# A change to a kernel

A Trainium2 kernel in Tile. Each change is traced through the code before it is run; then its result is given, and at the end why.

## The reference

~~~python
import jax, jax.numpy as jnp
from jax import lax
import numpy as np
D_MODEL = 1024
BATCH = 1
SEQ = 1024
DEPTH = 2
CHUNK = 64
N_A_LAYERS = DEPTH // 2
N_B_LAYERS = DEPTH - N_A_LAYERS
GMLP_BLOCK = 128
GMLP_WIDTH = D_MODEL
GMLP_GROUPS = 8
GMLP_GROUP_DIM = GMLP_WIDTH // GMLP_GROUPS
N_HEADS = 16
HEAD_DIM = D_MODEL // N_HEADS
LEFT_CHUNKS = 8
BAND = (LEFT_CHUNKS + 1) * CHUNK
PAD = LEFT_CHUNKS * CHUNK
REL_CLIP = 128
REL_SIZE = 2 * REL_CLIP + 1
D_FF = ((8 * D_MODEL // 3 + 127) // 128) * 128
CONV_WIDTH = 3
EPS = 1e-6
NEG_INF = -1e30
kernel_name = "hybrid_gmlp_chunkattn_yoco_convffn"
def rmsnorm(x, g):
    xf = x.astype(jnp.float32)
    y = xf * lax.rsqrt(jnp.mean(xf * xf, axis=-1, keepdims=True) + EPS)
    return (y * g.astype(jnp.float32)).astype(x.dtype)
def gmlp_mixer(h, w_in, v_norm_g, w_s, b_s, w_out):
    B, S, _ = h.shape
    z = jax.nn.gelu(h @ w_in)
    u, v = jnp.split(z, 2, axis=-1)
    v = rmsnorm(v, v_norm_g)
    pos_chunk = jnp.arange(GMLP_BLOCK) // CHUNK
    mask = pos_chunk[:, None] >= pos_chunk[None, :]
    w = jnp.where(mask[None], w_s, 0)
    v = v.reshape(B, S // GMLP_BLOCK, GMLP_BLOCK, GMLP_GROUPS, GMLP_GROUP_DIM)
    s = jnp.einsum('gij,bnjgc->bnigc', w, v) + b_s.T[None, None, :, :, None]
    out = u * s.reshape(B, S, GMLP_WIDTH)
    return out @ w_out
def chunk_attention(h, k, v, w_q, rel_bias, w_o):
    B, S, _ = h.shape
    nc = S // CHUNK
    scale = HEAD_DIM ** -0.5
    q = (h @ w_q).reshape(B, nc, CHUNK, N_HEADS, HEAD_DIM) * scale
    qc = jnp.moveaxis(q, 1, 0)
    kp = jnp.pad(k, ((0, 0), (PAD, 0), (0, 0), (0, 0)))
    vp = jnp.pad(v, ((0, 0), (PAD, 0), (0, 0), (0, 0)))
    qi = jnp.arange(CHUNK)[:, None]
    kj = jnp.arange(BAND)[None, :]
    rel_idx = jnp.clip(qi - kj + PAD, -REL_CLIP, REL_CLIP) + REL_CLIP
    bias = rel_bias[:, rel_idx].astype(jnp.float32)
    def one_chunk(args):
        c, qb = args
        start = c * CHUNK
        kb = lax.dynamic_slice_in_dim(kp, start, BAND, axis=1)
        vb = lax.dynamic_slice_in_dim(vp, start, BAND, axis=1)
        sc = jnp.einsum('bqhd,bkhd->bhqk', qb, kb).astype(jnp.float32) + bias
        valid = (start - PAD + jnp.arange(BAND)) >= 0
        sc = jnp.where(valid[None, None, None, :], sc, NEG_INF)
        p = jax.nn.softmax(sc, axis=-1).astype(vb.dtype)
        return jnp.einsum('bhqk,bkhd->bqhd', p, vb)
    o = lax.map(one_chunk, (jnp.arange(nc), qc))
    o = jnp.moveaxis(o, 0, 1).reshape(B, S, N_HEADS * HEAD_DIM)
    return o @ w_o
def conv_ffn(h, w_in, conv_w, conv_b, w_down):
    a = h @ w_in
    C = a.shape[-1]
    a = lax.conv_general_dilated(
        a, conv_w[:, None, :].astype(a.dtype), window_strides=(1,),
        padding=[(CONV_WIDTH - 1, 0)], dimension_numbers=('NWC', 'WIO', 'NWC'),
        feature_group_count=C) + conv_b
    up, gate = jnp.split(a, 2, axis=-1)
    return (jax.nn.silu(gate) * up) @ w_down
def setup_inputs(seed: int = 0) -> dict:
    key = jax.random.key(seed)
    ks = jax.random.split(key, 20)
    nrm = lambda k, shape, s: jax.random.normal(k, shape, jnp.float32) * s
    gain = lambda k, shape: 1.0 + nrm(k, shape, 0.02)
    HD = N_HEADS * HEAD_DIM
    return {
        "x": nrm(ks[0], (BATCH, SEQ, D_MODEL), 1.0),
        "a_norm_g": gain(ks[1], (N_A_LAYERS, D_MODEL)),
        "a_w_in": nrm(ks[2], (N_A_LAYERS, D_MODEL, 2 * GMLP_WIDTH), D_MODEL ** -0.5),
        "a_v_norm_g": gain(ks[3], (N_A_LAYERS, GMLP_WIDTH)),
        "a_w_s": nrm(ks[4], (N_A_LAYERS, GMLP_GROUPS, GMLP_BLOCK, GMLP_BLOCK), GMLP_BLOCK ** -0.5),
        "a_b_s": 1.0 + nrm(ks[5], (N_A_LAYERS, GMLP_GROUPS, GMLP_BLOCK), 0.01),
        "a_w_out": nrm(ks[6], (N_A_LAYERS, GMLP_WIDTH, D_MODEL), GMLP_WIDTH ** -0.5),
        "kv_norm_g": gain(ks[7], (D_MODEL,)),
        "w_kv": nrm(ks[8], (D_MODEL, 2 * HD), D_MODEL ** -0.5),
        "b_norm_g": gain(ks[9], (N_B_LAYERS, D_MODEL)),
        "b_w_q": nrm(ks[10], (N_B_LAYERS, D_MODEL, HD), D_MODEL ** -0.5),
        "b_rel_bias": nrm(ks[11], (N_B_LAYERS, N_HEADS, REL_SIZE), 0.5),
        "b_w_o": nrm(ks[12], (N_B_LAYERS, HD, D_MODEL), HD ** -0.5),
        "f_norm_g": gain(ks[13], (DEPTH, D_MODEL)),
        "f_w_in": nrm(ks[14], (DEPTH, D_MODEL, 2 * D_FF), D_MODEL ** -0.5),
        "f_conv_w": nrm(ks[15], (DEPTH, CONV_WIDTH, 2 * D_FF), CONV_WIDTH ** -0.5),
        "f_conv_b": nrm(ks[16], (DEPTH, 2 * D_FF), 0.01),
        "f_w_down": nrm(ks[17], (DEPTH, D_FF, D_MODEL), D_FF ** -0.5),
        "final_norm_g": gain(ks[18], (D_MODEL,)),
    }
def reference(x, a_norm_g, a_w_in, a_v_norm_g, a_w_s, a_b_s, a_w_out,
              kv_norm_g, w_kv, b_norm_g, b_w_q, b_rel_bias, b_w_o,
              f_norm_g, f_w_in, f_conv_w, f_conv_b, f_w_down, final_norm_g):
    B, S, _ = x.shape
    h = x
    k_shared = v_shared = None
    for l in range(DEPTH):
        if l < N_A_LAYERS:
            h = h + gmlp_mixer(rmsnorm(h, a_norm_g[l]), a_w_in[l], a_v_norm_g[l],
                               a_w_s[l], a_b_s[l], a_w_out[l])
        else:
            if l == N_A_LAYERS:
                kv = rmsnorm(h, kv_norm_g) @ w_kv
                k_shared, v_shared = jnp.split(kv, 2, axis=-1)
                k_shared = k_shared.reshape(B, S, N_HEADS, HEAD_DIM)
                v_shared = v_shared.reshape(B, S, N_HEADS, HEAD_DIM)
            j = l - N_A_LAYERS
            h = h + chunk_attention(rmsnorm(h, b_norm_g[j]), k_shared, v_shared,
                                    b_w_q[j], b_rel_bias[j], b_w_o[j])
        h = h + conv_ffn(rmsnorm(h, f_norm_g[l]), f_w_in[l], f_conv_w[l],
                         f_conv_b[l], f_w_down[l])
    return rmsnorm(h, final_norm_g)
_drawn_inputs = setup_inputs
def setup_inputs(seed=0):
    import zlib
    import numpy as np
    out = dict(_drawn_inputs(seed))
    spreads = {}
    factors = {'a_norm_g': 2.825,
     'a_v_norm_g': 6.2,
     'a_b_s': 8.0,
     'kv_norm_g': 8.0,
     'b_norm_g': 8.0,
     'f_norm_g': 3.267,
     'f_conv_b': 6.822,
     'final_norm_g': 8.412,
     'b_rel_bias': 3.492}
    for name, (base, spread) in spreads.items():
        noise = np.random.default_rng([zlib.crc32(name.encode()), seed]).standard_normal(out[name].shape)
        drawn = base * np.exp(spread * noise) if base else spread * noise
        out[name] = __import__('jax').numpy.asarray(drawn.astype(out[name].dtype))
    for name, factor in factors.items():
        out[name] = (out[name] * factor).astype(out[name].dtype)
    return out
~~~

## The kernel

This version passes the check below. Parts that the changes do not touch are left out, as marked.

~~~python
from contextlib import ExitStack
from itertools import chain, cycle
import numpy as np
import concourse.bass as bass
import concourse.tile as tile
from concourse import mybir
from concourse._compat import with_exitstack
F32 = mybir.dt.float32
F32R = mybir.dt.float32r
AF = mybir.ActivationFunctionType
ALU = mybir.AluOpType
AX = mybir.AxisListType
PSUM = bass.MemoryType.PSUM
DRAM = bass.MemoryType.DRAM
P = 128
T = 1024
D = 1024
H = 512
KD = D // P
NB = T // P
FF = 2816
# ... lines 22 to 28 stand in the diff
C_AG, C_VG, C_KVG, C_BG, C_FG = 0, 8, 16, 24, 32
C_CW = 48
C_CB = C_CW + 2 * 3 * 2 * NF
C_B256 = C_CB + 2 * 2 * NF
C_N = C_B256 + NH
def f32(ap):
    return ap.bitcast(F32)
@with_exitstack
def trunk(ctx: ExitStack, tc: tile.TileContext, x, a_win, a_wv, a_wst, a_bs, a_wout, w_kv, w_q, w_o,
          f_win, f_wdown, bias, cst, consts, fgain, out):
    nc = tc.nc
    V, S, G = nc.vector, nc.scalar, nc.gpsimd
    ctx.enter_context(tc.manual_schedule(engines={mybir.EngineType.PE}))
    clock, pending, inside = [0.0], [], [False]
    behind = {}
# ... lines 44 to 51 left out
    def put_off(us, fn):
        pending.append((clock[0] + us, len(pending), fn))
        pending.sort(key=lambda e: e[0])
# ... lines 55 to 57 left out
    cp = ctx.enter_context(tc.tile_pool(name="cp", bufs=1))
    yp = ctx.enter_context(tc.tile_pool(name="yp", bufs=16))
    wp = ctx.enter_context(tc.tile_pool(name="wp", bufs=4))
    dp = ctx.enter_context(tc.tile_pool(name="dp", bufs=1, space=DRAM))
    psum = {}
    def open_psum(n, bufs, small=4):
# ... lines 64 to 66 left out
    def open_small(bufs=4):
# ... lines 68 to 90 left out
    cc = cp.tile([P, C_N], F32, name="cc")
# ... lines 92 to 100 left out
    def col(c):
        return cc[:, c:c + 1]
    def split(hi, lo, src, eng=V):
        behind[S] = S.copy(hi, src)
        return eng.tensor_tensor(lo, src, f32(hi), op=ALU.subtract)
# ... lines 106 to 112 left out
    def load_w(src, gain=None, pool=None, new=None, lo=None, raw=None, at=None):
# ... lines 114 to 125 left out
        return tuple(Halves(t) for t in zip(*ws))
    def proj(ps, w, xs):
        for _ in products(ps, w, xs, range(KD), KD - 1):
            pass
    def products(ps, w, xs, ks, last, first=0):
# ... lines 131 to 145 left out
    halves = [slice(0, H), slice(H, T)]
# ... lines 147 to 150 left out
        behind[G] = G.tensor_tensor(r[:, :n], v[:, :n], mhalf[:, :n], op=ALU.pow)
        return r
    def spread(r, pool, eng=None):
# ... lines 154 to 170 left out
    def square_sum(acc, h, m, pool, cs=slice(0, H), apart=False, eng=(2,)):
        if m < 2:
            acc.append(pool.tile([P, H], F32, tag="acc", name="acc", bufs=accs[0]))
# ... lines 174 to 178 left out
        if m == KD - 1 and apart:
            acc.append(sq)
            return
        a = acc[0 if m == KD - 1 else m % 2][:, cs]
        (G if m in eng else V).tensor_tensor(a, a, sq, op=ALU.add)
        if m == KD - 2 and not (apart and cs.start):
            V.tensor_tensor(a, a, acc[1][:, cs], op=ALU.add)
    def rstd_rows(acc, pool, then, cs=slice(0, H)):
        pt = psS("pm")
        sums = [acc[0][:, cs], *([acc[1][:, cs]] if len(acc) > 2 and cs.start else []), *acc[2:]]
        n = (cs.stop - cs.start) // P
        for k, a in enumerate(sums):
            for i in range(n):
                nc.tensor.matmul(pt[:, i:i + 1], a[:, i * P:(i + 1) * P], ones[:, 0:1], start=k == i == 0,
                                 stop=k == len(sums) - 1, skip_group_check=True)
# ... lines 194 to 206 left out
    def norm(h, acc, t, X):
        def scale(r):
            bc = spread(r, npl, S)
            def tile_k(k):
                y = h[k][:, halves[t]]
                V.tensor_tensor(y, y, bc, op=ALU.mult)
                X[f"B{1 + k // 4}{1 + t}"][k % 4] = b = new_y()
                split(*b, y, V if k % 2 else G)
            def sums(k):
                (y11, y12), (y21, y22) = [[h[i][:, hs] for hs in halves] for i in (k, k + 4)]
                V.tensor_tensor(y11, y12, y11, op=ALU.subtract)
                V.tensor_tensor(y12, y22, y12, op=ALU.subtract)
                V.tensor_tensor(y22, y22, y11, op=ALU.subtract)
                G.tensor_tensor(y21, y21, y22, op=ALU.subtract)
            for i in range(KD):
# ... lines 222 to 228 stand in the diff
    tpool, late = {}, []
    def new_x():
        return {n: [None] * 4 for n in ("B12", *RIGHT.values())}
    def new_t():
        return tuple(tpool["p"].tile([P, H], F32R, tag=n, name=n) for n in ("th", "tl"))
    def norm_first(h, acc, gain, X, waits=(4.0, 6.0), lo=None):
        def scale(r):
            bc = spread(r, npl)
            def tile_k(k):
                y = h[k][:, halves[0]]
                V.scalar_tensor_tensor(y, y, col(gain + k), bc, op0=ALU.mult, op1=ALU.mult)
                X["B21" if k >= 4 else "B11"][k % 4] = b = new_y()
                split(*b, y, lo or (V if k % 2 else G))
            for k in range(KD):
                put_off(0.9 * k, lambda k=k: tile_k(k))
        put_off(waits[0], lambda: rstd_rows(acc, npl, lambda r: put_off(waits[1], lambda: scale(r))))
    def norm_second(h, acc, gain, X, wait=3.6):
        def scale(r):
            bc = spread(r, npl, S)
            def ys_of(k):
                return [[h[i][:, hs] for hs in halves] for i in (k, k + 4)]
            def part(n, k, new, y, eng=V):
                X[n][k] = b = new()
                split(*b, y, eng)
            def row(work, parts):
                for k, fn in enumerate(work):
                    fn(k)
# ... lines 256 to 258 left out
            def scaled(k):
                y = h[k][:, halves[1]]
                V.scalar_tensor_tensor(y, y, col(gain + k), bc, op0=ALU.mult, op1=ALU.mult)
            def t1(k):
                (y11, y12), _ = ys_of(k)
                V.tensor_tensor(y11, y12, y11, op=ALU.subtract)
            def t2(k):
# ... lines 266 to 268 left out
                (V if k == 3 else G).tensor_tensor(y21, y21, y22, op=ALU.subtract)
# ... lines 270 to 276 left out
        put_off(wait, lambda: rstd_rows(acc, npl, lambda r: put_off(3.2, lambda: scale(r))))
# ... lines 278 to 289 left out
    def block_sum(A, n, new, eng):
        if n not in A:
            a, b, op = {"S1": ("A21", "A22", ALU.add), "S2": ("S1", "A11", ALU.subtract),
                        "S3": ("A11", "A21", ALU.subtract), "S4": ("A12", "S2", ALU.subtract)}[n]
            a, b = block_sum(A, a, new, eng), block_sum(A, b, new, eng)
            A[n] = new()
            eng.tensor_tensor(A[n], a, b, op=op)
        return A[n]
# ... lines 298 to 300 left out
    npl = npool_ctx.enter_context(tc.tile_pool(name="npl", bufs=3, side="right", reuse_waits="tile"))
    h_all, h = new_h(hp)
    hsave = [dp.tile([KD, P, T], F32, name=f"hsave{i}") for i in range(3)]
# ... lines 304 to 308 left out
    X = new_x()
# ... lines 310 to 319 left out
    rs, rb, vr = [None] * 2, [None] * 2, [None] * 2
    vs = [[h_all[c, t] for c in range(2)] for t in range(2)]
    class Half:
# ... lines 323 to 329 left out
        def load(self, j):
# ... lines 331 to 370 left out
        def norm(self):
            V.tensor_reduce(self.vms, self.vst, axis=AX.X, op=ALU.add)
            vr[self.t] = rstd_of(self.vms, 4, npl)
    class Columns:
        def __init__(self, c):
            self.cs, self.w, self.raw = halves[c], [None] * KD, {}
        def load(self, k, raw=None):
# ... lines 378 to 380 left out
        def split(self, k, lo=V):
            self.w[k] = new_w() if k == KD - 1 else tuple(cw.tile([P, H], F32R, tag=n, name=n) for n in ("ch", "cl"))
            split(*self.w[k], self.raw[k], lo)
    def by_tile(ps, t, n, c, ks=range(KD)):
# ... lines 385 to 391 left out
        for _ in range(n):
# ... lines 393 to 467 left out
    a3 = u_ctx.enter_context(tc.tile_pool(name="a3", bufs=2, reuse_waits="tile"))
    def spatial(g, t):
# ... lines 470 to 472 left out
        vh, vl = (a3.tile([P, H], F32R, tag=n, name=n) for n in ("vh", "vl"))
# ... lines 474 to 491 left out
    def out_sums(m):
        rows = [a3.tile([P, T], F32, tag="sr", name="sr") for _ in range(2)]
        for i in range(2):
            nc.sync.dma_start(rows[i], a_wout[m + 4 * i].rearrange("p k c -> p (k c)"))
        A = {f"A{n + 1}{k + 1}": rows[n][:, halves[k]] for n in range(2) for k in range(2)}
# ... lines 497 to 524 left out
    def out_a(after):
# ... lines 526 to 530 left out
        with tc.tile_pool(name="dxa", bufs=4, reuse_waits="tile") as dx, \
                tc.tile_pool(name="dua", bufs=2, side="right", reuse_waits="tile") as du:
# ... lines 533 to 537 left out
            def load(p, what, i):
# ... lines 539 to 550 left out
            def make():
# ... lines 552 to 558 left out
                eng = G if what == "x" and (p in (6, 7, 5, 3) or p == 1 and i % 2) else V
                with tc.issue_after(order[S].ins) if order else ExitStack(), \
                        tc.issue_after(order[V].ins) if order and eng is V else ExitStack():
                    lo = split(*parts, raw.pop(item), eng)
# ... lines 563 to 567 left out
            s1, acc = [None] * 4, [[], []]
            def whole(p, m, ps):
                (h11, h12), (h21, h22) = ([h[i][:, hs] for hs in halves] for i in (m, m + 4))
                if p == 1:
                    s1[m] = du.tile([P, H], F32, tag="s1", name="s1", bufs=4)
# ... lines 573 to 610 left out
    def ffn(l, X):
        gs = {n: dp.tile([P, NP, H], F32, name=f"g{n}{l}") for n in RIGHT.values()}
        ds = {f"S{i}": dp.tile([P, NP, H], F32, name=f"dS{i}{l}") for i in range(1, 5)}
# ... lines 614 to 617 left out
        tpool["p"] = left.enter_context(tc.tile_pool(name=f"tp{l}", bufs=12, reuse_waits="tile"))
# ... lines 619 to 622 left out
        def open_right():
            catch_up()
            npool_ctx.close()
            f["S"] = right.enter_context(tc.tile_pool(name=f"fS{l}", bufs=4, side="right", reuse_waits="tile"))
# ... lines 627 to 637 left out
        def load(j):
# ... lines 639 to 643 left out
        def make():
# ... lines 645 to 655 left out
            src = block_sum(blocks[j], p if x else LEFT[p], lambda: f["S"].tile([P, H], F32, tag="S", name="S"), V)
# ... lines 657 to 664 left out
        def conv(j, part):
            src, c = state[j]["ps"][part], part * NF + j
# ... lines 667 to 686 left out
        def down_sums(q):
            rows = [next(rings["d"]) for _ in range(2)]
# ... lines 689 to 691 left out
            A = {f"A{n + 1}{k + 1}": rows[k][:, halves[n]] for n in range(2) for k in range(2)}
# ... lines 693 to 743 left out
    def down(l, gs, ds, hold, after, aside={}):
        wd = f_wdown[l].rearrange("(q e p) c -> p q e c", e=2, p=P)
        with tc.tile_pool(name=f"dx{l}", bufs=4, reuse_waits="tile") as dx, \
                tc.tile_pool(name=f"du{l}", bufs=2, side="right", reuse_waits="tile") as du, ExitStack() as entry:
# ... lines 748 to 752 left out
            def load(p, q):
                n = min(2, NP - q)
                g, d = (dx.tile([P, 2, H], F32, tag="raw", name="raw") if (sets[0] % 4 >= 2) != (sets[0] >= 20) else new_raw([P, 2, H])
                        for _ in range(2))
                sets[0] += 1
                src = {1: wd[:, q:q + n, 0, halves[0]], 2: wd[:, q:q + n, 1, halves[0]],
                       4: wd[:, q:q + n, 1, halves[1]]}
                with tc.issue_after(behind["down"].ins) if sets[0] > 1 else ExitStack():
                    nc.sync.dma_start(d[:, :n, :], src[p] if p in src else ds[LEFT[p]][:, q:q + n, :])
                    behind["down"] = nc.sync.dma_start(g[:, :n, :], gs[RIGHT[p]][:, q:q + n, :])
                for i in range(n):
                    raw[p, q + i] = d[:, i, :], g[:, i, :]
            def make():
                p, q = steps[len(ready)]
                if (p, q) not in raw:
                    load(p, q)
                d, g = raw.pop((p, q))
                w, x = None, new_y()
                if l and len(ready) == len(steps) - 1:
                    w = tuple(du.tile([P, H], F32R, tag=n, name=n, bufs=1) for n in ("wlh", "wll"))
                w = w or new_w()
                for parts, src in ((w, d), (x, g)):
                    with tc.issue_after(order[S].ins) if S in order else ExitStack(), \
                            tc.issue_after(order[V].ins):
                        order[V] = split(*parts, src)
                    order[S] = behind[S]
                ready.append((w, x))
            order = {V: behind["turn"]}
            s1, acc = [None] * 4, [[], []]
            def whole(p, m, ps, cs=slice(0, H), sums=None):
                (h11, h12), (h21, h22) = ([h[i][:, hs] for hs in halves] for i in (m, m + 4))
                if p == 1:
                    s1[m] = du.tile([P, H], F32, tag="s1", name="s1", bufs=4)
                    S.copy(s1[m], ps)
                    return
                if p in (6, 7):
# ... lines 789 to 795 stand in the diff
                behind["h"] = V.tensor_tensor(x, ps[:, cs], x, op=ALU.add)
                if not l:
                    (nc.scalar if t else nc.sync).dma_start(hsave[1][m + 4 * (p in (5, 4)), :, halves[t]], x)
                square_sum(sums or acc[t], x, k, npl, cs, bool(sums))
            accs[0] = 4
            bank = {b: [psum[n][i][:, hs] for hs in halves for n in ("up", "gate")] for i, b in enumerate("ab")}
            for n, (p, q) in enumerate(steps):
                while len(ready) < min(n + 4, len(steps)):
                    make()
                if n in range(8, 24, 2):
                    k = n // 2 - 4
                    for hs in halves:
                        nc.sync.dma_start(h[k][:, hs], hold[k, :, hs])
# ... lines 809 to 815 stand in the diff
                def tiles(m, todo, cs=slice(0, H)):
                    ps, ms = bank[b][m], slice(m * P, (m + 1) * P)
                    for k in todo:
                        q = steps[k][1]
                        (wh, wl), (xh, xl) = ready[k]
                        for i, (w, x) in enumerate(((wh, xh), (wl, xh), (wh, xl))):
                            nc.tensor.matmul(ps[:, cs], w[:, ms], x[:, cs], start=q == i == 0 and p in (1, 6, 5, 4),
                                             stop=q == NP - 1 and i == 2, skip_group_check=True)
                            tick(cs.stop - cs.start)
                    return ps
                if n == len(steps) - end and l:
                    for cs in (slice(0, H // 2), slice(H // 2, H)):
                        sums = list(acc[1])
                        for m in range(4):
                            whole(p, m, tiles(m, range(n, n + end), cs), cs, sums)
                        after(1, sums, cs)
# ... lines 832 to 843 left out
                if p in (4, 3):
                    after(int(p == 3), acc[int(p == 3)])
# ... lines 846 to 848 left out
        nonlocal h_ctx, h_all, h
        h_ctx = ExitStack()
        hp = h_ctx.enter_context(tc.tile_pool(name="hb", bufs=1, side="right", reuse_waits="tile"))
        h_all, h = new_h(hp)
        open_n(l)
    def open_n(l):
        nonlocal npool_ctx, npl
        npool_ctx = ExitStack()
# ... lines 857 to 879 stand in the diff
    TEES = {"T1": (0, 0), "T2": (1, 1), "T3": (0, 1), "T4": (1, 0)}
    def values():
        order = (1, 2, 3, 6, 7, 5, 4)
        pairs = [new_raw([P, 2, H]) for _ in range(2)]
        s1 = [r[:, j, :] for r in pairs for j in range(2)]
        x4 = vx.tile([P, 4, H], F32, tag="x", name="x", bufs=1)
        x = [x4[:, m, :] for m in range(4)]
        bank, wv, xt = [None] * 4, {}, {}
        def weight(p, k):
            raw = vx.tile([P, H], F32, tag="raw", name="raw")
            w = wv[p, k] = tuple(vw.tile([P, H], F32R, tag=n, name=n) for n in ("vwh", "vwl"))
            n = LEFT[p]
            if n in va:
                nc.sync.dma_start(raw, va[n][k])
                split(*w, raw)
                return
            i, k = 4 * int(n[1]) - 4, k + 4 * int(n[2]) - 4
            nc.sync.dma_start(raw.rearrange("p (m c) -> p m c", c=P), value_rows(i, k, 4))
            c = col(C_KVG + k)
            S.activation(w[0], raw, AF.Copy, scale=c)
            V.scalar_tensor_tensor(w[1], raw, c, f32(w[0]), op0=ALU.mult, op1=ALU.subtract)
        def operand(p, m):
            n, ms = RIGHT[p], slice(m * P, (m + 1) * P)
            if n in X:
                return [tuple(a[:, ms] for a in X[n][k]) for k in range(4)]
            return [tuple(a[:, k, :] for a in xt[p, m]) for k in range(4)]
        def tee(p, m):
# ... lines 907 to 921 stand in the diff
            elif p == 2:
                out(0, 0, m, ps)
            elif p == 3:
                V.tensor_tensor(x[m], ps, s1[m], op=ALU.add)
            elif p == 6:
                V.tensor_tensor(x[m], ps, x[m], op=ALU.add)
# ... lines 928 to 937 stand in the diff
            weight(*todo.pop(0))
        for n, (p, m) in enumerate(steps):
            if p in (2, 6, 4) and m == 0:
                yield
            if todo:
                weight(*todo.pop(0))
            if n + 2 < len(steps):
# ... lines 945 to 947 left out
            while RIGHT[p] in X and None in X[RIGHT[p]] or RIGHT[p] in TEES and (p, m) not in xt:
                pending.pop(0)[2]()
            for k, (xh, xl) in enumerate(operand(p, m)):
                wh, wl = wv[p, k]
                for i, (a, b) in enumerate(((xh, wh), (xh, wl), (xl, wh))):
                    nc.tensor.matmul(bank[m], a, b, start=p not in (2, 7) and k == i == 0, stop=k == 3 and i == 2,
                                     skip_group_check=True)
                    tick()
            whole(p, m, bank[m])
    rows = [(slice(0, 64), slice(64, P)), (slice(64, P), slice(0, 64))]
# ... lines 958 to 964 stand in the diff
        for tl, off in ((QE[c], P), (KM[c], P + T)):
            for hs in halves:
                e = places()
                nc.sync.dma_start(e[oth], consts[oth, off + hs.start:off + hs.stop])
                S.copy(tl[oth, hs], e[oth])
    parts = {(0, what): [dp.tile([P, T], F32, name=f"{what}0{n}") for n in ("hi", "lo")] for what in "qk"}
    def part(what, hi, lo, ps):
        if what == "q":
            S.mul(hi, ps, 0.125)
            V.scalar_tensor_tensor(lo, ps, 0.125, f32(hi), op0=ALU.mult, op1=ALU.subtract)
        else:
            S.copy(hi, ps)
            V.tensor_tensor(lo, ps, f32(hi), op=ALU.subtract)
    def stage(hd, cs, what="mes"):
        p, c = divmod(hd, 2)
        own, oth = rows[c]
        q, k = parts[p, "q"], parts[p, "k"]
        if "e" in what:
            G.memset(f32(QE[c][own.stop % P:own.stop % P + 1, cs]), 0.0)
        for n, dst, src in (("m", KM[c][own], k[0]), ("e", QE[c][own], q[0]), ("s", QS[c][own], q[0]), ("s", QS[c][oth], q[1]),
                            ("s", KS[c][own], k[1]), ("s", KS[c][oth], k[0])):
            if n in what:
                src = src[own, cs]
                nc.sync.dma_start(f32(dst[:, cs]), src if src.dtype == F32 else f32(src))
    class Max:
        def __init__(self, hd, bt, ma, mb, mr, junk):
            self.hd, self.c, self.bt, self.ma, self.mb, self.mr, self.junk = hd, hd % 2, bt, ma, mb, mr, junk
        def block(self, b):
            c, bt, ma, mb = self.c, self.bt, self.ma, self.mb
            q = QE[c][:, b * P:(b + 1) * P]
            n2 = 1 if b == 0 else 2
            k0 = max(b - 4, 0)
            ps = psS("mx")[:, 0:n2 * P]
            nc.tensor.matmul(ps, q, KM[c][:, (b + 1 - n2) * P:(b + 1) * P], start=True, stop=True)
            tick(ps.shape[1])
            V.tensor_tensor_reduce(self.junk()[:, :n2 * P], ps, bt[:, (2 - n2) * P:2 * P], 1.0, -3e38, op0=ALU.add, op1=ALU.max,
                                   accum_out=mb[:, b:b + 1])
            if b >= 2:
                ps = psS("mx")[:, 0:(b - 1 - k0) * P]
                nc.tensor.matmul(ps, q, KM[c][:, k0 * P:(b - 1) * P], start=True, stop=True)
                tick(ps.shape[1])
                V.reduce_max(ma[:, b:b + 1], ps, axis=AX.X)
            if b == NB - 1:
                V.scalar_tensor_tensor(mb[:, 2:], ma[:, 2:], col(C_B256 + self.hd), mb[:, 2:], op0=ALU.add, op1=ALU.max)
        def row(self):
            row = 64 if self.c == 0 else 0
# ... lines 1011 to 1020 left out
    with tc.tile_pool(name="vt", bufs=3, reuse_waits="tile") as vt, tc.tile_pool(name="vx", bufs=3, reuse_waits="tile") as vx, \
            tc.tile_pool(name="vw", bufs=6, reuse_waits="tile") as vw:
        w2 = {what: weights(0, what) for what in "qk"}
        put_off(8.0, lambda: constant_rows(0, lambda: npl.tile([P, H], F32, tag="f", name="e")))
        ys = [None] * 2
        def first_max():
            place = h_all[1, 1]
            mx = Max(0, load_bias(1, 0, place[:, 0, 0:2 * P]), place[:, 1, 0:NB], place[:, 1, NB:2 * NB], lambda: mr0,
                     lambda: place[:, 2, 0:2 * P])
            for b in range(NB):
                put_off(3.0 + 1.4 * b, lambda b=b: mx.block(b))
            put_off(16.0, mx.row)
        for t, _ in enumerate(values()):
            if t == 2:
                for hs in halves:
                    stage(0, hs, "s")
                continue
            ys[t] = X["B11"] + X["B21"] if t == 0 else X["B12"] + X["B22"]
            for what in "qk":
                ps = psS("qk")
                proj(ps, w2[what], ys[t])
                both = [npl.tile([P, H], F32R, tag="acc", name=f"{what}{n}", bufs=4) for n in ("hi", "lo")]
                part(what, *both, ps)
                for d, a in zip(parts[0, what], both):
                    nc.sync.dma_start(d[:, halves[t]], f32(a))
            stage(0, halves[t], "me")
            if t:
                raw1 = new_raw([P, KD, P])
                w1 = {what: weights(1, what, raw1) for what in "qk"}
                put_off(12.0, first_max)
# ... lines 1051 to 1053 left out
    osave = dp.tile([2, KD, P, T], F32, name="osave")
    dens = [[[dp.tile([2, H], F32, name=f"{n}{p}{t}") for n in ("den", "rden")] for t in range(2)] for p in range(KD - 1)]
    bt = bt_ctx.enter_context(tc.tile_pool(name="bt", bufs=3, reuse_waits="tile"))
    def operand(p, what, w, t):
        hs = halves[t]
        ps = psP("qkv")
        yield from products(ps, w, ys[t], range(KD), LAST)
        if t == 0:
            parts[p, what] = [bt.tile([P, T], F32R, tag=f"t{n}", name=f"t{n}") for n in ("hi", "lo")]
        part(what, *(a[:, hs] for a in parts[p, what]), ps)
    close_psum()
    LAST = KD - 1
    os_ = [[None] * KD, [None] * KD]
    def psO(name):
        return psum["a"].tile([P, H], F32, tag="po", name=name)
# ... lines 1069 to 1075 stand in the diff
    hr = {}
    with tc.tile_pool(name="b1", bufs=1, reuse_waits="tile") as b1, \
            tc.tile_pool(name="b2", bufs=2, reuse_waits="tile") as b2, \
# ... lines 1079 to 1086 stand in the diff
            G.memset(f32(VL[c][:, :, oth]), 0.0)
        def heads():
            order = [(p, what) for p in range(1, KD) for what in "qk"]
            w = w1["q"]
            for n, (p, what) in enumerate(order):
                nw = w1["k"] if n == 0 else weights(*order[n + 1]) if n + 1 < len(order) else None
# ... lines 1093 to 1102 stand in the diff
                       lambda: b1.tile([P, 2 * P], F32, tag="junk", name="junk"))
        def new_bias(n, hd):
            return load_bias(n, hd, b2.tile([P, 2 * P], F32, tag=f"bias{n}", name="bias"))
        marks = [None] * 3
        class Head:
            def __init__(self, hd, bt, done):
                self.hd, self.c, self.bt, self.done = hd, hd % 2, bt, done
                self.po = [None, None]
                self.p = {}
            def score(self, kb):
                c, bt = self.c, self.bt
                nq = min(5, NB - kb)
                n2 = min(2, nq)
                ks = slice(kb * P, (kb + 1) * P)
# ... lines 1117 to 1120 left out
                def product(a, b):
                    ps = psS("st")[:, :b - a]
                    cols = slice(q0 + a, q0 + b)
                    nc.tensor.matmul(ps, KM[c][:, ks], QE[c][:, cols], start=True, stop=False)
                    tick(b - a)
                    nc.tensor.matmul(ps, KS[c][:, ks], QS[c][:, cols], start=False, stop=True)
# ... lines 1127 to 1129 left out
                marks[0] = V.tensor_tensor(pf[:, :n2], near[:, :n2], bt[:, :n2], op=ALU.add)
                S.activation(pf[:, :n2], pf[:, :n2], AF.Exp)
                if nq > 2:
                    far = near[:, n2:] if nq <= 4 else product(n2, n)
                    S.activation(pf[:, n2:n], far, AF.Exp, bias=col(C_B256 + self.hd))
                ph = b3.tile([P, 5 * P], F32R, tag="ph", name="ph")
                pl = b3.tile([P, 5 * P], F32R, tag="pl", name="pl")
                marks[1] = S.copy(ph[:, :n], pf[:, :n])
                marks[2] = G.tensor_tensor(pl[:, :n], pf[:, :n], f32(ph[:, :n]), op=ALU.subtract)
                self.p[kb] = (ph, pl)
            def value(self, kb):
                c, (ph, pl) = self.c, self.p.pop(kb)
                q0 = kb * P
                lo_end = q0 + min(5, NB - kb) * P
                for t, (a, b) in enumerate(((q0, min(lo_end, H)), (max(q0, H), lo_end))):
# ... lines 1145 to 1159 left out
        class Pair:
# ... lines 1161 to 1163 left out
            def done(self, c, t, po):
                own, oth = rows[c]
                if c == 0:
                    self.o[t] = b2.tile([P, H], F32, tag="o", name="o")
                    self.den[t] = b2.tile([P, H], F32, tag="den", name="den")
                p = self.p
                if p < LAST:
                    row = slice(oth.start, oth.start + 1)
                    S.copy(self.den[t][row], po[row])
                    nc.sync.dma_start(dens[p][t][0][c:c + 1], self.den[t][row])
                else:
                    S.copy(self.den[t][own], po[oth])
# ... lines 1176 to 1178 left out
                o, den = self.o[t], self.den[t]
                stays = t == 0 and p >= LAST - 1
                if p == LAST and t == 0:
                    os_[t][p] = oh, ol = new_y()
                elif not stays:
                    oh, ol = (b1.tile([P, H], F32R, tag=n, name=n) for n in ("oh", "ol"))
                def piece(i):
                    cs = slice(i * P, (i + 1) * P)
                    with tc.issue_after(marks[0].ins):
                        V.reciprocal(den[:, cs], den[:, cs])
                    V.tensor_tensor(o[:, cs], o[:, cs], den[:, cs], op=ALU.mult)
                    if i == 3:
                        split(oh, ol, o)
                        if t:
                            store()
                def turned():
                    with tc.issue_after(marks[0].ins):
# ... lines 1196 to 1198 left out
                    for i in range(2):
                        nc.sync.dma_start(den[rows[i][0]], r[i].partition_broadcast(64))
                    put_off(waits[1], scale)
                def scale():
                    with tc.issue_after(marks[0].ins):
                        V.tensor_tensor(o, o, den, op=ALU.mult)
                    if stays:
                        os_[t][p] = new_y()
                        split(*os_[t][p], o)
                        return
                    split(oh, ol, o)
                    put_off(2.5 if p < LAST - 1 else 0, store)
                def store():
                    nc.sync.dma_start(osave[0, p, :, halves[t]], f32(oh))
                    nc.sync.dma_start(osave[1, p, :, halves[t]], f32(ol))
                if p == LAST:
# ... lines 1215 to 1229 stand in the diff
            next(fill)
            early += 1
        def output(todo):
            for m, ks, bank, aside in todo:
                ps = bank("wo")
                yield from products(ps, ws[m], os_[0], ks, ks[-1] if aside else None, ks[0])
                if aside:
                    V.tensor_tensor(hr[m], ps, hr[m], op=ALU.add)
                else:
                    outs[m] = ps
        def load_hr(i):
            place = f32(bt.tile([P, T], F32R, tag=("thi", "tlo")[i % 2], name="hr"))
            for j in range(2):
                hr[2 * i + j] = place[:, halves[j]]
                with tc.issue_after(behind["row"].ins):
                    nc.sync.dma_start(hr[2 * i + j], hsave[1][2 * i + j, :, halves[0]])
        outs, head, waiting, ws = {}, None, [], {}
        loads = {100: 2, 102: 3, 106: 4, 109: 5, 112: 0, 115: 1, 118: 6, 122: 7}
        left = 2 * 6 * KD * LAST - early
        ends = 13 * NB
        mid, end = {1: (1,), 2: (3,), 3: (5,), 4: (7,)}, {0: (0,), 1: (2,), 2: (4,), 3: (6,)}
        for s in range(NH * NB):
            hd, i = divmod(s, NB)
            p, c = divmod(hd, 2)
            if i == 0:
                if c == 0:
                    pair = Pair(p)
                head = Head(hd, bs.pop(hd), pair.done)
                mx = None
# ... lines 1259 to 1262 left out
            if s == ends:
                for _ in fill:
                    pass
                for k in range(LAST - 2):
                    load_o(k, 0)
                for i2 in (1, 2):
                    load_hr(i2)
                fill = output([(m, range(LAST - 2), psP, True) for m in (2, 3, 4, 5)] +
                              [(m, range(LAST), psP, False) for m in (0, 1)])
            if s == ends + 6:
                load_o(LAST - 2, 0)
            if s in loads:
                m = loads[s]
                with ExitStack() as after:
                    for ins in marks:
# ... lines 1278 to 1283 stand in the diff
            head.score(i)
            waiting.append((head, i))
            if i == 0 and hd + 1 < NH:
                mx = new_max(hd + 1)
                if hd:
                    stage(hd + 1, halves[1])
            if i == LAG + 1 and hd + 1 < NH:
# ... lines 1291 to 1297 stand in the diff
                next(fill, None)
            if hd + 1 < NH:
# ... lines 1300 to 1306 stand in the diff
            for _ in range(n - n // 2):
                next(fill, None)
            if mx:
                for b in end.get(i, ()):
                    mx.block(b)
        for _ in fill:
            pass
        two = range(LAST - 2, LAST)
        fill = output([(7, range(LAST), psS, True), *((m, two, psS, False) for m in (2, 3, 4)), (6, range(LAST), psO, False),
                       (5, two, psS, False)])
        for h0, b in waiting:
            for _ in range(14):
                next(fill)
            h0.value(b)
        for _ in fill:
            pass
        catch_up()
# ... lines 1324 to 1331 stand in the diff
                if t == 0:
                    ps = outs.get(m) or psP("wo")
                    for _ in products(ps, ws[m], os_[0], [LAST], LAST, 0 if m in outs else LAST):
                        pass
                    if m == 5:
                        for k in range(KD):
                            nc.sync.dma_start(h[k][:, halves[1]], hsave[1][k, :, halves[1]])
                else:
                    ps = psP("wo")
                    proj(ps, ws[m], os_[t])
                add = V.tensor_tensor(h[m][:, halves[t]], ps, h[m][:, halves[1]] if t else hr[m], op=ALU.add)
                if m == 5:
                    behind["res"] = add
                nc.sync.dma_start(hsave[2][m, :, halves[t]], h[m][:, halves[t]])
                square_sum(acc, h[m][:, halves[t]], m, npl)
            (norm_second if t else norm_first)(h, acc, C_FG + KD, X)
# ... lines 1348 to 1353 left out
        ps = psS("fin")
# ... lines 1355 to 1364 left out
    def final(n, acc, cs=slice(0, H)):
        if not fg:
            for j in range(2):
                fg.append(yp.tile([P, H], F32, tag="yl", name="fg"))
                nc.scalar.dma_start(fg[j], fgain[halves[j]].partition_broadcast(P))
        i0, blocks = cs.start // P, range(cs.start // P, cs.stop // P)
        def rows(r, i, j):
            ps, o = back(n, i, j), new_o()
            with tc.issue_after(behind["h"].ins):
# ... lines 1374 to 1391 left out
    gs, ds = ffn(1, X)
# ... lines 1393 to 1443 left out
def kernel(**inputs):
# ... lines 1445 to 1448 left out
    for name, a in arrays_of(inputs).items():
        a = np.ascontiguousarray(a)
        arrays[f"in_{name}"] = a
        args.append(nc.dram_tensor(f"in_{name}", a.shape, mybir.dt.from_np(a.dtype), kind="ExternalInput").ap())
    args.append(nc.dram_tensor("out_0", (T, D), F32, kind="ExternalOutput").ap())
# ... lines 1454 to 1457 left out
~~~

## The check

Each version is built for the chip and then run in the instruction-level simulator with its race detector on. The run must end, and the outputs must be finite and agree with the reference within bounds. A version can fail by a data race, a semaphore race, a deadlock, NaN or inf, wrong values, a read of memory that it has not written, or a refusal by the build. The simulator fills memory that was never written with NaN and refuses most reads of bytes that still belong to an earlier tile. Tile gives a tile its slot at its first write; tiles of one tag take their slots in the order in which the code first writes them, while other ready work may be reordered; a deadlock over slots is found when the kernel is built.

## Change 1, to the kernel above

~~~diff
--- before.py
+++ after.py
@@ -22,7 +22,7 @@
 NF = FF // P
 NP = NF // 2
 NH = 16
-START = 56
+START = 64
 LAG = 2
 EPS = 1e-6
 NEG = -1e30
@@ -222,7 +222,7 @@
                 put_off(0.9 * i, lambda k=(i + 4 * t) % KD: tile_k(k))
             if t:
                 for k in range(4):
-                    put_off(7.5 + 2.2 * k, lambda k=k: sums(k))
+                    put_off(7.5 + 4.5 * k, lambda k=k: sums(k))
         put_off(9.0 if t else 8.5, lambda: rstd_rows(acc, npl, lambda r: put_off(2.9 if t else 6.0, lambda: scale(r))))
     LEFT = {1: "A11", 2: "A12", 3: "S4", 4: "A22", 5: "S1", 6: "S2", 7: "S3"}
     RIGHT = {1: "B11", 2: "B21", 3: "B22", 4: "T4", 5: "T1", 6: "T2", 7: "T3"}
@@ -789,7 +789,7 @@
                     u = du.tile([P, H], F32, tag="u", name="u")
                     V.tensor_tensor(u, ps, s1[m], op=ALU.add)
                     for x in ((h12,) if p == 6 else (h21, h22)):
-                        behind["adds"] = G.tensor_tensor(x, x, u, op=ALU.add)
+                        G.tensor_tensor(x, x, u, op=ALU.add)
                     return
                 x, t, k = {2: (h11, 0, m), 5: (h22, 1, m), 4: (h21, 0, m + 4), 3: (h12, 1, m + 4)}[p]
                 x = x[:, cs]
@@ -809,7 +809,8 @@
                 if n == 24:
                     entry.close()
                 if n in aside:
-                    aside[n]()
+                    for fn in aside[n]:
+                        fn()
                 b = "a" if p in (1, 2, 5, 3) else "b"
                 if n > len(steps) - end:
                     continue
@@ -857,23 +858,31 @@
         npl = npool_ctx.enter_context(tc.tile_pool(name=f"nd{l}", bufs=3, side="right", reuse_waits="tile"))
     gs, ds = ffn(0, X)
     open_n(0)
-    vd = [dp.tile([NB, P, D], F32, name=f"v{n}") for n in ("hi", "lo")]
+    vd = dp.tile([NB, P, D], F32, name="vd")
     va = {f"S{i}": dp.tile([4, P, H], F32, name=f"vA{i}") for i in range(1, 5)}
     X = {n: [None] * 4 for n in ("B11", "B21", "B12", "B22")}
     def value_rows(n, k, width=KD):
         return w_kv[KD + n:KD + n + width, :, k, :].rearrange("m p c -> p m c")
-    def value_sums(k):
-        rows = [vs.tile([P, T], F32, tag="vr", name="vr") for _ in range(2)]
+    held = {}
+    def value_load(k):
+        held[k] = [vs.tile([P, T], F32, tag="vr", name="vr") for _ in range(2)]
         for j in range(2):
-            nc.sync.dma_start(rows[j].rearrange("p (m c) -> p m c", c=P), value_rows(0, k + 4 * j))
-            c = C_KVG + k + 4 * j
-            with tc.issue_after(behind["adds"].ins):
-                G.tensor_tensor(rows[j], rows[j], cc[:, c:c + 1].broadcast_to([P, T]), op=ALU.mult)
-        A = {f"A{n + 1}{j + 1}": rows[j][:, halves[n]] for n in range(2) for j in range(2)}
-        for n in va:
-            nc.sync.dma_start(va[n][k], block_sum(A, n, lambda: vs.tile([P, H], F32, tag="vS", name="vS", bufs=8), G))
+            nc.sync.dma_start(held[k][j].rearrange("p (m c) -> p m c", c=P), value_rows(0, k + 4 * j))
+    def value_gain(k):
+        rows = held[k]
+        for j in range(2):
+            S.mul(rows[j], rows[j], col(C_KVG + k + 4 * j))
+        held[k] = {f"A{n + 1}{j + 1}": rows[j][:, halves[n]] for n in range(2) for j in range(2)}
+    def value_sum(k, n):
+        nc.sync.dma_start(va[n][k], block_sum(held[k], n, lambda: vs.tile([P, H], F32, tag="vS", name="vS", bufs=8), G))
+    aside = {}
+    for k, (load, first) in enumerate(((24, 28), (28, 36), (38, 48), (48, 57))):
+        aside.setdefault(load, []).append(lambda k=k: value_load(k))
+        aside.setdefault(first - 1, []).append(lambda k=k: value_gain(k))
+        for i in range(4):
+            aside.setdefault(first + 2 * i, []).append(lambda k=k, i=i: value_sum(k, f"S{i + 1}"))
     with tc.tile_pool(name="vs", bufs=4, side="right", reuse_waits="tile") as vs:
-        down(0, gs, ds, hsave[0], lambda t, acc: norm(h, acc, t, X), {46 + 7 * k: lambda k=k: value_sums(k) for k in range(4)})
+        down(0, gs, ds, hsave[0], lambda t, acc: norm(h, acc, t, X), aside)
     close_psum()
     def weights(p, what, raw=None):
         return load_w(w_q[p] if what == "q" else w_kv[p], C_BG if what == "q" else C_KVG, raw=raw)
@@ -907,15 +916,13 @@
             if RIGHT[p] in TEES:
                 xt[p, m] = b = [vt.tile([P, 4, P], F32R, tag=n, name=n) for n in ("vth", "vtl")]
                 split(*b, h_all[TEES[RIGHT[p]]][:, :, m * P:(m + 1) * P], G if m % 2 else V)
-        def out(n, t, m, src, eng=V):
-            hi, lo = (npl.tile([P, H], F32R, tag="acc", name=a, bufs=4) for a in ("vh", "vl"))
-            split(hi, lo, src, eng)
-            for d, a in zip(vd, (hi, lo)):
-                nc.sync.dma_start(d[4 * t + m, :, halves[n]], f32(a))
-        def added(ps, b):
-            c = npl.tile([P, H], F32, tag="f", name="c")
-            V.tensor_tensor(c, ps, b, op=ALU.add)
-            return c
+        def out(n, t, m, ps, b=None):
+            c = npl.tile([P, H], F32, tag="acc", name="c", bufs=4)
+            if b is None:
+                S.copy(c, ps)
+            else:
+                V.tensor_tensor(c, ps, b, op=ALU.add)
+            nc.sync.dma_start(vd[4 * t + m, :, halves[n]], c)
         def whole(p, m, ps):
             if p == 1:
                 S.copy(s1[m], ps)
@@ -928,10 +935,10 @@
             elif p == 7:
                 V.tensor_tensor(s1[m], ps, s1[m], op=ALU.add)
             elif p == 5:
-                out(1, 1, m, added(ps, s1[m]), G)
-                out(0, 1, m, added(ps, x[m]))
+                out(1, 1, m, ps, s1[m])
+                out(0, 1, m, ps, x[m])
             else:
-                out(1, 0, m, added(ps, s1[m]))
+                out(1, 0, m, ps, s1[m])
         todo = [(p, k) for p in order for k in range(4)]
         steps = [(p, m) for p in order for m in range(4)]
         for _ in range(4):
@@ -958,7 +965,7 @@
     b0_ctx, bt_ctx = ExitStack(), ExitStack()
     open_raw(3)
     b0 = b0_ctx.enter_context(tc.tile_pool(name="b0", bufs=1, reuse_waits="tile"))
-    QE, QS, KM, KS = ([b0.tile([P, T], F32R, name=f"{n}0")] for n in ("qe", "qs", "km", "ks"))
+    KS, QE, QS, KM = ([b0.tile([P, T], F32R, name=f"{n}0")] for n in ("ks", "qe", "qs", "km"))
     mr0 = b0.tile([NB, P], F32R, name="mr0")
     def constant_rows(c, places):
         oth = rows[c][1]
@@ -1069,7 +1076,7 @@
     def psP(name):
         return psum["a"].tile([P, H], F32, tag="pr", name=name)
     def load_o(k, t, pool=None, at=None):
-        os_[t][k] = oh, ol = at or (tuple(pool.tile([P, H], F32R, tag=n, name=n, bufs=KD - 2) for n in ("oh", "ol")) if pool
+        os_[t][k] = oh, ol = at or (tuple(pool.tile([P, H], F32R, tag=n, name=n, bufs=KD - 3) for n in ("oh", "ol")) if pool
                                     else new_y())
         nc.sync.dma_start(f32(oh), osave[0, k, :, halves[t]])
         behind["o"] = nc.sync.dma_start(f32(ol), osave[1, k, :, halves[t]])
@@ -1079,8 +1086,7 @@
             tc.tile_pool(name="b3", bufs=3, reuse_waits="tile") as b3:
         for place, n in ((QE, "qe"), (QS, "qs"), (KM, "km"), (KS, "ks")):
             place.append(b1.tile([P, T], F32R, name=f"{n}1"))
-        VH, VL = ([b1.tile([P, NB, P], F32R, name=f"{n}{c}") for c in range(2)] for n in ("vh", "vl"))
-        put_off(7.0, lambda: constant_rows(1, lambda: b2.tile([P, H], F32, tag="o", name="e")))
+        VH, VL = ([(b1 if c else bt).tile([P, NB, P], F32R, name=f"{n}{c}", bufs=1) for c in range(2)] for n in ("vh", "vl"))
         for c in range(2):
             oth = rows[c][1]
             G.memset(f32(VH[c][:, :, oth]), 1.0)
@@ -1093,10 +1099,10 @@
                 for t in range(2):
                     yield from operand(p, what, w, t)
                 w = nw
-        def stage_v(hd):
-            for dst, a in zip((VH, VL), vd):
-                nc.sync.dma_start(f32(dst[hd % 2][:, :, rows[hd % 2][0]]),
-                                  a[:, :, hd * 64:(hd + 1) * 64].rearrange("b p c -> p b c"))
+        def stage_v(hd, wait):
+            vh, vl = (v[hd % 2][:, :, rows[hd % 2][0]] for v in (VH, VL))
+            nc.sync.dma_start(f32(vl), vd[:, :, hd * 64:(hd + 1) * 64].rearrange("b p c -> p b c"))
+            put_off(wait, lambda: split(vh, vl, f32(vl), G))
         def new_max(hd):
             st = [b2.tile([P, NB], F32, tag=n, name=n) for n in ("ma", "mb")]
             return Max(hd, bm.pop(hd), *st, lambda: b2.tile([NB, P], F32R, tag="mr", name="mr", bufs=1),
@@ -1215,15 +1221,19 @@
                     for i in range(4):
                         put_off(0, lambda i=i: piece(i))
                     return
-                waits = (8.0, 8.0) if stays else (9.0, 9.0 if p < LAST - 1 else 6.5)
+                waits = (8.0, 8.0) if stays else (10.5, 9.0 if p < LAST - 1 else 6.5)
                 few = b2.tile([P, 8], F32, tag="few", name="few")
                 nc.sync.dma_start(few.rearrange("p (c a) -> p c a", c=2), dens[p][t][0].rearrange("c (p a) -> p c a", a=4))
                 put_off(waits[0], turned)
         open_psum(H, 2)
+        tags = cycle(("o", "o", "den", "den"))
+        constant_rows(1, lambda: b2.tile([P, H], F32, tag=next(tags), name="e"))
         for hs in halves:
-            stage(1, hs)
-        stage_v(0)
+            stage(1, hs, "me")
         bs, bm = {0: new_bias(0, 0)}, {1: new_bias(1, 1)}
+        stage_v(0, 8.0)
+        for hs in halves:
+            stage(1, hs, "s")
         fill = heads()
         early = 0
         while pending or early < START:
@@ -1278,6 +1288,9 @@
                         after.enter_context(tc.issue_after(ins.ins))
                     ws[m] = load_w(w_o[m], new=None if s < ends else new_y, at=None if m < 6 else (QE[0], KM[0]) if m == 7 else
                                    [bt.tile([P, T], F32R, tag=n, name=n) for n in ("thi", "tlo")])
+            if s == NH * NB - 4:
+                for k, a in enumerate((QS[0], VH[0].rearrange("p n c -> p (n c)"), VL[0].rearrange("p n c -> p (n c)"))):
+                    load_o(k, 1, at=[a[:, hs] for hs in halves])
             if s == NH * NB - 6:
                 for i2 in (0, 3):
                     load_hr(i2)
@@ -1291,7 +1304,7 @@
                 bs[hd + 1] = new_bias(0, hd + 1)
                 if hd + 2 < NH:
                     bm[hd + 2] = new_bias(1, hd + 2)
-                stage_v(hd + 1)
+                stage_v(hd + 1, 6.0)
             if i == 6 and hd + 2 < NH:
                 stage(hd + 2, halves[0])
             for _ in range(n // 2):
@@ -1300,7 +1313,7 @@
                 for b in mid.get(i, ()):
                     mx.block(b)
                 if i == 5:
-                    put_off(0.5, mx.row)
+                    put_off(1.2, mx.row)
             if len(waiting) > LAG:
                 h0, b = waiting.pop(0)
                 h0.value(b)
@@ -1324,8 +1337,8 @@
     open_h("b")
     X = new_x()
     with tc.tile_pool(name="wo", bufs=2, reuse_waits="tile") as wop:
-        for k in range(KD):
-            load_o(k, 1, wop, [(QS, KS)[k][0][:, hs] for hs in halves] if k < 2 else None)
+        for k in range(3, KD):
+            load_o(k, 1, wop)
         for t in range(2):
             acc = []
             for m in range(KD):
~~~

### Trace

1. The diff, hunk by hunk.
- `START` goes from 56 to 64, so more of `fill` is issued before the heads.
- The four `sums(k)` of the second half's norm move to 7.5 + 4.5k.
- `behind["adds"]` goes, and `aside` now maps a step to a list of functions.
- `vd` becomes one F32 DRAM tile. `value_sums` splits into `value_load`, `value_gain` and `value_sum` (tags `vr`, `vS`).
- `out` writes one F32 tile (tag `acc`), and `added` goes.
- The `b0` tiles are made KS first.
- Tag `oh`/`ol` in `wop` drops to 5 slots.
- `VH[0]` and `VL[0]` move from `b1` to `bt`. `constant_rows(1)` becomes immediate, on tags `o` and `den`.
- `stage_v` loads F32 into VL and splits later.
- The `turned` wait goes to 10.5 and `mx.row` to 1.2. `load_o(0..2, 1)` moves to s = 124, into `QS[0]`, `VH[0]`, `VL[0]`.

2. `aside` keys by hand.
- k=0: load 24, gain 27, sums 28, 30, 32, 34.
- k=1: load 28, gain 35, sums 36 to 42.
- k=2: load 38, gain 47, sums 48 to 54.
- k=3: load 48, gain 56, sums 57 to 63.

With 7 products of NP = 11 there are 77 steps, so all run before the tail. Does `vr` (4 slots, 2 per k) run out? k=2 needs the rows of k=0 at 38, whose last reader `S4 = A12 - S2` is issued at 34. k=3 at 48 needs the rows of k=1, last read at 42. `vS` has 8 slots for two k's, and S1 to S4 are made in dependency order. The pool's size is unchanged. It closes.

3. Operands: `S.mul(rows[j], rows[j], col(...))` has an SBUF input, an SBUF output and a per-partition [P,1] factor. The Trainium skill's ScalarE page allows a `[128,1]` pointer scale. Whether the wrapper takes an AP is not printed; `S.activation(..., scale=c)` with the same `col` is used in `weight`. The GpSimd sums read only SBUF. The lost `issue_after(behind["adds"].ins)` was a placement edge, and the data edges come from the tiles.

4. `sums` timing: T1 to T4 are read from `h_all` by `tee`. Can a tee be issued before the last `sums`, now at 21.0 µs after `scale` instead of 14.1? `scale` for t = 1 comes at 9.0 + 2.9, about 12 µs after the last product if `rstd_rows` adds nothing. The last `sums` is then near 33 µs.

On the other side, a value step is 12 matmuls of 512 columns, about 2.56 µs at 2.4 GHz. The q/k projections at the first yield are 48 matmuls, about 10 µs. Step 10, the earliest two-step look-ahead for p = 6, is near 10 × 2.56 + 10 = 35 µs. The margin is small but positive. Lines 945 to 947 and the `tick` rate are left out. The loop `while ... (p, m) not in xt: pending.pop(0)[2]()` suggests that tees also sit in the time-sorted queue, which would put them later still. This stays a risk, not a finding.

5. `out`: p = 2 calls `out(0, 0, m, ps)` and takes S.copy from PSUM; the others use one PSUM input plus `x[m]` or `s1[m]`, which is legal on VectorE. The `acc` tile is [P, H] of 4 bytes, the same size as the q/k tiles of that tag. One tile replaces two, so slot pressure falls. All of `vd` is written: n in {0,1}, t in {0,1}, m in 0..3. It closes.

6. `stage_v`: `f32(vl)` is [128, 8, 64] and so is `vd[...]` rearranged. Then `split(vh, vl, f32(vl), G)` gives hi by ScalarE and lo by GpSimd in place, element on element. VL holds raw F32 until then. Can a value product be traced first?

Head hd+1 first uses VH at its i = 2; the load is traced at i = 3 of hd with wait 6.0. For hd = 14, the blocks of 128 columns in between are 15 + 8+15 + 6+15 + 4+12 + 2+9 + 10+6 + 10+3 + 10 = 125, plus 15 for the max. That is 17920 columns, about 7.5 µs, before any `fill`. 6.0 is shorter, so the split is traced first. For head 0 the loop `while pending or early < START` drains the queue. The old reads of the same-parity head end at i = 1, before the load at i = 3.

7. `constant_rows(1)`: it calls `places()` four times, with tags o, o, den, den at two slots each, so no slot is waited for. It writes rows 0 to 63 of `QE[1]` and `KM[1]`. `stage(1, hs, "me")` then zeroes row 0 of `QE[1]` (`own.stop % P` = 0) before the max pass. Later heads of that parity also zero this row and do not rewrite the constants, so the order agrees. "s" follows and fills QS and KS before head 1 scores.

8. `START`: the total is 14 × 2 × 24 = 672 = 2·6·KD·LAST. If `n` spreads the rest evenly, 608 over 104 steps is about 5.85 per step. The new k of pair 2 reuses the slot of pair 1's q (3 slots) at 168 yields, near s = 17.8. `stage(3, halves[1])`, the last reader, is traced at s = 16. For pair 7 it is about 99.8 against 96. It closes on that spread.

9. Waits 10.5 + 9: o has two slots, and the next pair's t = 0 copy comes one head later. A head is 23040 + about 23950 columns, near 19.6 µs, against 19.5 plus grain. Could the new o be traced before the old `scale`? Possibly. But the multiply in `scale` is VectorE work whose printed edges include the `den` load and `marks[0]`, and nothing in `scale` needs the new o. Ready work may be reordered, so no cycle forms. The store at +22 µs precedes `load_o(5, 0)` at s = 110 (done near s = 93, about 2.5 µs a step).

`mx.row` at 1.2: from i = 5 to the next head there are 42 blocks, about 2.2 µs, which is enough unless hidden lines of `row` defer further.

10. s = 124 is head 15, i = 4. Head 14's last value was popped at i = 1 and its scores ended at s = 119, so `QS[0]`, `VH[0]` and `VL[0]` are dead. Views of [P, 1024] give two halves of 512. `osave` for k = 0..2 was stored long before. `bt` holds its tiles past the `b1` block, where they are read as `os_[1]`. `wop` makes k = 3..7, five tiles for 5 slots. `QE[0]` and `KM[0]` stay with `ws[7]`.

11. Space: `b1` loses 8 KiB and `bt` gains 8 KiB, so attention is level. The output phase gains 8 and loses 4, after `b1`, `b2` and `b3` close. The total cannot be formed.

12. Weighing: no certain fault was found. The riskiest new access is the in-place split of VL before the first value product, closed by wait 6.0 against 7.5 µs and by the draining loop. The later `sums` against `tee` is the likeliest way to wrong values. The forecast is a pass.

Verdict before the run: it passes the check (chance of passing: 75 in 100).

### Result

The version passed the check.

## Why change 1 passed

A near version produced NaN or inf:

~~~text
NonfiniteError: vA2_6356 has 65536 nan elements, 100%
~~~

From that version to this one:

~~~diff
--- before.py
+++ after.py
@@ -878,8 +878,8 @@
     aside = {}
     for k, (load, first) in enumerate(((24, 28), (28, 36), (38, 48), (48, 57))):
-        aside[load] = [lambda k=k: value_load(k)]
-        aside[first - 1] = [lambda k=k: value_gain(k)]
+        aside.setdefault(load, []).append(lambda k=k: value_load(k))
+        aside.setdefault(first - 1, []).append(lambda k=k: value_gain(k))
         for i in range(4):
-            aside[first + 2 * i] = aside.get(first + 2 * i, []) + [lambda k=k, i=i: value_sum(k, f"S{i + 1}")]
+            aside.setdefault(first + 2 * i, []).append(lambda k=k, i=i: value_sum(k, f"S{i + 1}"))
     with tc.tile_pool(name="vs", bufs=4, side="right", reuse_waits="tile") as vs:
         down(0, gs, ds, hsave[0], lambda t, acc: norm(h, acc, t, X), aside)
~~~

The change spreads 24 actions (a load, a gain and four sums for each of four k) over 21 step keys, and three keys are used twice. Key 28 holds `value_sum(0, "S1")` and the load of k=1. Key 38 holds `value_sum(1, "S2")` and the load of k=2. Key 48 holds `value_sum(2, "S1")` and the load of k=3. `aside.setdefault(load, []).append(...)` keeps both, and `for fn in aside[n]` runs both. The gain keys 27, 35, 47 and 56 meet no other key.

The near version's `aside[load] = [...]` replaces the list, so those three sums never run. The later sums still build S1 or S2 inside `block_sum`, because it recurses, but only `value_sum` issues the DMA into `va`. Blocks S1/0, S2/1 and S1/2 therefore stay unwritten in DRAM.

`values()` takes products in the order 1, 2, 3, 6, 7, 5, 4, and `LEFT[6]` is S2, so S2/1 is the first missing block read. The message names `vA2_6356` with 65536 elements, which is 128 × 512, one [P, H] block, 100% NaN. That fits `va["S2"][1]`. The rule comes from the code (list assignment replaces) and from the stated check (unwritten memory is NaN).

The trace in hindsight. The forecast was right. Step 2 decides: it lists every key, with 28, 38 and 48 each standing both as a load and as a sum, and closes slots and order. It does not remark that the keys collide or that `setdefault(...).append` keeps both, so the real risk is closed only in passing. Step 12 names the VL split as riskiest instead. Step 2's tail claim, step 4's margin, step 6's value count, step 9's row timing and step 10's `bt` lifetime rest partly on left-out lines. The pass settles the doubts about `tee`, `scale` and space for this simulator and build only; nothing is settled for the chip.

To carry over. When work is rescheduled into a table keyed by step, list all keys, find those used twice, and check that the insertion appends and the caller runs every entry. For each dropped entry, ask which DRAM block it alone writes.
